# A change to a kernel

A Trainium2 kernel in raw Bass. Each change is traced through the code before it is run; then its result is given, and at the end why.

## The inputs

From the reference program:

~~~python
D_MODEL = 1024
BATCH = 1
SEQ = 1024
DEPTH = 1
DEC_BATCH = 1
DEC_SEQ = 32
PAST_LEN = 1024
CHUNK = 64
D_MIX = D_MODEL
D_RET = D_MIX // 2
H_RET = 4
DK_RET = D_RET // H_RET
DV_RET = DK_RET
D_CONV = D_MIX - D_RET
CONV_W = 3
D_IN = 4 * D_RET + 3 * D_CONV
ROPE_THETA = 10000.0
RMS_EPS = 1e-6
PEER_HEADS = 8
N_KEYS = 128
N_EXPERTS = N_KEYS * N_KEYS
PEER_TOPK = 16
D_KEY = 256
D_KEY_HALF = D_KEY // 2
PEER_BLOCK = 256
kernel_name = "hybrid_retention_shortconv_peer_stream_step"
_drawn_inputs = setup_inputs
def setup_inputs(seed: int = 0) -> dict:
    key = jax.random.key(seed)
    ks = jax.random.split(key, 16)
    nrm = jax.random.normal
    f32 = jnp.float32
    return {
        "x_prompt": nrm(ks[0], (BATCH, SEQ, D_MODEL), f32),
        "x_sample": nrm(ks[1], (DEC_BATCH, DEC_SEQ, D_MODEL), f32),
        "state_ret": nrm(ks[2], (DEPTH, DEC_BATCH, H_RET, DK_RET, DV_RET), f32),
        "state_conv": nrm(ks[3], (DEPTH, DEC_BATCH, CONV_W - 1, D_CONV), f32),
        "norm_mix_g": 1.0 + 0.02 * nrm(ks[4], (DEPTH, D_MODEL), f32),
        "w_in": nrm(ks[5], (DEPTH, D_MODEL, D_IN), f32) * D_MODEL ** -0.5,
        "conv_w": nrm(ks[6], (DEPTH, CONV_W, D_CONV), f32) * CONV_W ** -0.5,
        "w_out": nrm(ks[7], (DEPTH, D_MIX, D_MODEL), f32) * D_MIX ** -0.5,
        "norm_ffn_g": 1.0 + 0.02 * nrm(ks[8], (DEPTH, D_MODEL), f32),
        "peer_wq": nrm(ks[9], (DEPTH, D_MODEL, PEER_HEADS * D_KEY), f32) * D_MODEL ** -0.5,
        "peer_keys1": nrm(ks[10], (DEPTH, PEER_HEADS, N_KEYS, D_KEY_HALF), f32) * D_KEY_HALF ** -0.5,
        "peer_keys2": nrm(ks[11], (DEPTH, PEER_HEADS, N_KEYS, D_KEY_HALF), f32) * D_KEY_HALF ** -0.5,
        "peer_u": nrm(ks[12], (DEPTH, N_EXPERTS, D_MODEL), f32) * D_MODEL ** -0.5,
        "peer_v": nrm(ks[13], (DEPTH, N_EXPERTS, D_MODEL), f32) * PEER_HEADS ** -0.5,
        "norm_final_g": 1.0 + 0.02 * nrm(ks[14], (D_MODEL,), f32),
    }
def setup_inputs(seed=0):
    import zlib
    import numpy as np
    out = dict(_drawn_inputs(seed))
    spreads = {}
    factors = {'norm_ffn_g': 2.89, 'norm_final_g': 2.874}
    for name, (base, spread) in spreads.items():
        noise = np.random.default_rng([zlib.crc32(name.encode()), seed]).standard_normal(out[name].shape)
        drawn = base * np.exp(spread * noise) if base else spread * noise
        out[name] = __import__('jax').numpy.asarray(drawn.astype(out[name].dtype))
    for name, factor in factors.items():
        out[name] = (out[name] * factor).astype(out[name].dtype)
    return out
~~~

## The kernel

This version passes the check below. Parts that the changes do not touch are left out, as marked.

~~~python
from contextlib import ExitStack
import concourse.bass as bass
from concourse import mybir
F32 = mybir.dt.float32
I32 = mybir.dt.int32
U32 = mybir.dt.uint32
ALU = mybir.AluOpType
ACT = mybir.ActivationFunctionType
AX_X = mybir.AxisListType.X
P = 128
D = 1024
KC = D // P
SEQ = 1024
DEC = 32
TOK = SEQ + DEC
TILES = SEQ // P
SAMPLE = TILES
H = 4
RET = H * P
CH = (D - RET) // P
PH = 8
BLK = 2 * PH
NK = 128
TOPK = 16
STEPS = PH * TOPK
QUADS = P // DEC
TOTAL = TILES * STEPS + STEPS // QUADS
RING = 7
BUFFERS = 3
UNIT = 256
# ... lines 31 to 33 left out
LOWEST = -3.0e38
GROUPS = [(0, 1), (2, 3), (4, 5), (6, 7, SAMPLE)]
ORDERS = [(0, 1), (2, 3), (4, 5), (SAMPLE, 6, 7)]
RANK = {t: r for r, t in enumerate(t for order in ORDERS for t in order)}
FIRST = -2 * STEPS
# ... lines 39 to 49 left out
def width(j):
    return sum(rows_of(t) for t in GROUPS[j])
# ... lines 52 to 59 left out
def mix_at(t):
    j = group_of(t)
    if t == 1:
        return 4
    return conv_at(j) + (24 if j in (1, 2) else 4) + MIX_EVERY * place(t)
def out_at(t):
    j = group_of(t)
    return max(mix_at(t) + 22, conv_at(j) + USE_EVERY * CONV_UNITS + 2 + 10 * place(t))
def x_turn_at(t):
    if t < 2:
        return first_use_at(0) - 4 + 16 * t
    return first_use_at(group_of(t)) - 10 + 4 * place(t)
# ... lines 72 to 78 stand in the diff
def x_turn(t):
    return [x[1:] for x in TURNS].index((t, "x"))
def last_turn_at(j):
    return max(x[0] for x in TURNS if group_of(x[1]) == j and x[2] == "xn")
PASSES = [(0, 0, (0,), -130, 4, 0), (0, 1, (0,), -106, 4, 0), (0, 2, (0,), 12, 3, 1), (0, 3, (0,), 22, 2, 1)]
PASSES += [(0, h, (0, 1), 43 + 14 * (h - 4), 3, 0) for h in range(4, PH)]
PASSES += [(0, h, (1,), 96 + 7 * h, 3, 0) for h in range(4)]
for j in range(1, len(GROUPS)):
    PASSES += [(j, h, GROUPS[j], last_turn_at(j) + 5 + 15 * h, 2, 0) for h in range(PH)]
SCORES = [(h, t) for _, h, tiles, *_ in PASSES for t in tiles]
CHOICES = [c for c in SCORES if c[1] != SAMPLE] + [c for c in SCORES if c[1] == SAMPLE]
def score(h, t):
    return SCORES.index((h, t))
def pick(h, t):
    return CHOICES.index((h, t))
# ... lines 94 to 99 left out
def keys_at(h, t):
    n = pass_of(h, t)
    return copy_at(n) + 1 + (3 if t == SAMPLE else 7 * PASSES[n][2].index(t))
def scores_at(h, t):
    return keys_at(h, t) + (1 if PASSES[pass_of(h, t)][4] > 2 else 2)
def choose_at(h, t):
    if (h, t) == (1, 0):
        return 0
    return choose_at(PH - 1, t - 1) + 7 * (h + 1) if t == SAMPLE else scores_at(h, t) + 1
# ... lines 109 to 115 stand in the diff
    return sum(keys_at(h, t) < slot for h, t in SCORES)
def turns_before(slot):
    return sum(x[0] < slot for x in TURNS)
def uses_of(j):
    out = []
# ... lines 121 to 145 left out
def taken_all(j):
    flat = [x[0] for u in USES[:j + 1] for x in u]
    by_act = sum(k in ("ret", "C") for k in flat)
    return by_act, len(flat) - by_act
# ... lines 150 to 169 left out
def layer_kernel(nc, xT, x, w_ret, w_conv, w_out, wq, keysT, uv, g_mix, g_ffn, g_fin, conv_par,
                 ret_state, cos_sin, decay_p, decay_s, edge_p, edge_s, block_decay, ident, sel, iota,
                 y, out_ret_p, out_ret_s, out_conv_p, out_conv_s):
    with ExitStack() as ctx:
        def sb(name, shape, dt=F32):
            return ctx.enter_context(nc.sbuf_tensor(name, shape, dt))
        def sem(name):
            return ctx.enter_context(nc.semaphore(name))
        wide = max(width(j) for j in range(len(GROUPS)))
        ring = sb("ring", [P, RING, 2 * D])
        w_out_sb = sb("w_out_sb", [P, KC, D])
        keys_sb = sb("keys_sb", [P, BLK, NK])
# ... lines 182 to 184 left out
        conv_out = sb("conv_out", [P, CH, wide])
# ... lines 186 to 190 left out
        top_v = sb("top_v", [P, 2, TOPK])
        top_i = sb("top_i", [P, 2, TOPK], U32)
        top_f = sb("top_f", [P, 2, TOPK])
        best_v = sb("best_v", [P, TOPK])
        best_i = sb("best_i", [P, TOPK], U32)
        half_i = sb("half_i", [P, TOPK, 2], U32)
        half_f = sb("half_f", [P, TOPK, 2])
        pick_f = sb("pick_f", [P, TOPK])
        idx = sb("idx", [P, 4, STEPS], I32)
        gate = sb("gate", [P, 4, STEPS])
        reduced = sb("reduced", [P, 2, PH])
        x1 = sb("x1", [P, 2, D])
        xn = sb("xn", [P, 3, D])
        dots = sb("dots", [P, RING])
        weights = sb("weights", [P, RING])
        g_ffn_sb = sb("g_ffn_sb", [P, D])
        g_fin_sb = sb("g_fin_sb", [P, D])
        ident_sb = sb("ident_sb", [P, P])
        iota_sb = sb("iota_sb", [P, TOPK])
# ... lines 210 to 214 left out
        state_p = sb("state_p", [P, H, P])
        state_s = sb("state_s", [P, H, P])
        eps_sb = sb("eps_sb", [P, 1])
# ... lines 218 to 220 left out
        stat = sb("stat", [P, 10])
# ... lines 222 to 228 left out
        pairs = pairs_left[:, 0, :].rearrange("p (i j) -> p i j", i=TOPK)
        left = pairs_left[:, 1, :]
        hot = pairs_left[:, :, :].rearrange("p a b -> p (a b)")
        sum_T = [xn[:, t % 3, :].rearrange("p (k t) -> p k t", k=KC) for t in range(TILES + 1)]
        folded_T = xn[:, 0, 0:KC * DEC].rearrange("p (k t) -> p k t", k=KC)
# ... lines 234 to 245 left out
        def gatedT_of(t):
            return vg_of(t)[:, RET:].rearrange("p (h c) -> p h c", h=H)
        def x1_of(t):
            return x1[:, t % 2, :] if t < SAMPLE else xn_in[:, 0:D]
        def xn_of(t):
            return xn[:, t % 3, :] if t < SAMPLE else xn_in[:, D:2 * D]
# ... lines 252 to 263 left out
        expert_sum = ctx.enter_context(nc.psum_tensor("expert_sum", [P, D], F32))
        x1_ps = ctx.enter_context(nc.psum_tensor("x1_ps", [P, D], F32))
        tp = ctx.enter_context(nc.psum_tensor("tp", [P, 2, 512], F32))
        mm = ctx.enter_context(nc.psum_tensor("mm", [P, 2, 512], F32))
        def bank_of(j, q):
            b = bank_index(j, q)
            return expert_sum[:, (b - 1) * 512:b * 512] if b else mm[:, 1, :]
        def pass_width(n):
# ... lines 272 to 277 stand in the diff
            if w <= 2 * P:
                return qT[:, s * 2 * P:s * 2 * P + w]
            return conv_tmp[:, 0, 0:w] if s else qT[:, 0:w]
        def xnT_of_first():
            return qk_of(0).rearrange("p (k c) -> p k c", k=KC)
        def xnT_of_pass(n):
            j, h, tiles = PASSES[n][:3]
            if tiles == (0,):
                return xnT_of_first()
            at = column(tiles[0])
            return xnT_of_group(j)[:, :, at:at + pass_width(n)]
        consts_in, w_out_in, keys_in, par_in, g_mix_in = (sem("consts_in"), sem("w_out_in"), sem("keys_in"),
# ... lines 290 to 295 stand in the diff
        x_in = [sem("x_in0"), sem("x_in1"), sem("x_in2")]
        cs_in, cs_second_in = sem("cs_in"), sem("cs_second_in")
        state_in = sem("state_in")
        state_out = sem("state_out")
        tails_ready, tails_out = sem("tails_ready"), sem("tails_out")
        x_squared, x_scaled = sem("x_squared"), sem("x_scaled")
        projected, act_took, dve_took = sem("projected"), sem("act_took"), sem("dve_took")
        TAKEN = dict(act=act_took, dve=dve_took)
        silu_done, rotated, qkT_ready, qkT_copied = (sem("silu_done"), sem("rotated"), sem("qkT_ready"),
                                                     sem("qkT_copied"))
        scores_ready, decayed_ready, ret_ready = sem("scores_ready"), sem("decayed_ready"), sem("ret_ready")
        ret_squared, ret_rooted, gated = sem("ret_squared"), sem("ret_rooted"), sem("gated")
        gatedT_ready, gatedT_copied = sem("gatedT_ready"), sem("gatedT_copied")
        wout_done, x1_ready, x1_squared, xn_ready = (sem("wout_done"), sem("x1_ready"), sem("x1_squared"),
                                                     sem("xn_ready"))
        xnT_ready, xnT_copied = sem("xnT_ready"), sem("xnT_copied")
        queried, query_copied, keyed, keyed_copied = (sem("queried"), sem("query_copied"), sem("keyed"),
                                                      sem("keyed_copied"))
        scores_read, exp_in, exp_done, chosen, gate_ready = (sem("scores_read"), sem("exp_in"), sem("exp_done"),
                                                             sem("chosen"), sem("gate_ready"))
# ... lines 316 to 318 left out
        slot_free = sem("slot_free")
        dotted, gelu_done, weighed, scaled = sem("dotted"), sem("gelu_done"), sem("weighed"), sem("scaled")
        sum_started, sum_copied, folded, sum_back = (sem("sum_started"), sem("sum_copied"), sem("folded"),
                                                     sem("sum_back"))
        sum_squared, sum_stat, y_ready = sem("sum_squared"), sem("sum_stat"), sem("y_ready")
# ... lines 324 to 328 left out
        def wait(eng, s, value):
            if value > 0:
                eng.wait_ge(s, value)
# ... lines 332 to 335 left out
        def started(*generators):
            return [[g, FIRST - 1] for g in generators]
        def bc(ap, axis, n):
            ap = ap.unsqueeze(axis)
            shape = list(ap.shape)
            shape[axis] = n
            return ap.broadcast_to(shape)
# ... lines 343 to 353 left out
        def end_of(t):
            return min((t + 1) * STEPS, TOTAL)
# ... lines 356 to 361 left out
        def _(sp):
# ... lines 363 to 459 left out
            programs = started(load_first(), load_stream(), load_consts(),
# ... lines 461 to 467 left out
            for t in range(TILES - 2, TILES + 1):
                y_stored(sp, t)
        @block.gpsimd
        def _(pool):
            for g in range(TOTAL):
                t, k = tile_of(g)
# ... lines 474 to 480 stand in the diff
                else:
                    pool.wait_ge(projected, use_at(0, "ret", g, 1) + 1)
                rows = idx[:, 1 if t == SAMPLE else t % 4, k:k + 1]
                pool.indirect_dma_start(ring[:, g % RING, :], None, uv,
                                        bass.IndirectOffsetOnAxis(ap=rows, axis=0)).then_inc(landed[g % RING], 16)
        @block.scalar
        def _(act):
# ... lines 488 to 490 left out
            act.activation(stat[:, 8:9], eps_sb[:, :], ACT.Sqrt).then_inc(root_table, 1)
            def norm(t):
# ... lines 493 to 502 left out
                act.activation(vg_of(t)[0:n, :], x_of(t)[0:n, :], ACT.Square,
                               accum_out=stat[0:n, 8:9]).then_inc(x_squared, 1)
                act.wait_ge(x_squared, 2 * r + 1)
                act.activation(stat[0:n, 8:9], stat[0:n, 8:9], ACT.Sqrt, bias=eps_sb[0:n, :],
                               scale=1.0 / D).then_inc(x_squared, 1)
            def projection(j):
                for q, (kind, unit, t, slot) in enumerate(USES[j]):
                    if kind not in ("ret", "C"):
                        continue
                    yield slot if slot in range(4) else slot + 4
                    act.wait_ge(projected, USES_BEFORE[j] + q + 1)
                    bank = bank_of(j, q)
                    if kind == "C":
                        if unit:
                            act.wait_ge(dve_took, taken(j, q - 1)[1])
                        act.activation(gate_c[:, 0:width(j)], bank[:, 0:width(j)], ACT.Copy).then_inc(act_took, 1)
                        continue
                    n, at = rows_of(t), (unit % 4) * UNIT
                    if unit in (0, 4):
                        wait(act, x1_ready, GROUPS[j][0])
                        if t == SAMPLE:
                            act.wait_ge(sum_started, 5)
                            y_stored(act, 3)
                    dst = qk_of(t) if unit < 4 else vg_of(t)
                    act.activation(dst[0:n, at:at + UNIT], bank[0:n, 0:UNIT], ACT.Copy).then_inc(act_took, 1)
            def retention(t):
                n, r, j = rows_of(t), RANK[t], group_of(t)
                at = mix_at(t)
                yield at
                act.wait_ge(act_took, taken(j, use_at(j, "ret", RET_UNITS - 1, t))[1])
                g = vg_of(t)[0:n, RET:]
                act.activation(g, g, ACT.Silu).then_inc(silu_done, 1)
                yield at + 5
                for i in range(2):
                    act.wait_ge(qkT_ready, 2 * r + i + 1)
                    act.activation(qkT[:, i * H:(i + 1) * H, 0:n],
                                   tp[:, i, :].rearrange("p (h c) -> p h c", h=H)[:, :, 0:n],
                                   ACT.Copy).then_inc(qkT_copied, 1)
                yield at + 16
                act.wait_ge(ret_squared, r + 1)
                act.activation(stat[0:n, 0:H], stat[0:n, 0:H], ACT.Sqrt, bias=eps_sb[0:n, :],
                               scale=1.0 / P).then_inc(ret_rooted, 1)
                yield at + 20
                act.wait_ge(gatedT_ready, r + 1)
                act.activation(gatedT_of(t)[:, :, 0:n], mm[:, 0, :].rearrange("p (h c) -> p h c", h=H)[:, :, 0:n],
                               ACT.Copy).then_inc(gatedT_copied, 1)
            def out(t):
# ... lines 550 to 555 stand in the diff
                act.activation(xn_of(t)[0:n, :], x1_of(t)[0:n, :], ACT.Square,
                               accum_out=stat[0:n, 4:5]).then_inc(x1_squared, 1)
                act.wait_ge(x1_squared, 2 * r + 1)
                act.activation(stat[0:n, 4:5], stat[0:n, 4:5], ACT.Sqrt, bias=eps_sb[0:n, :],
                               scale=1.0 / D).then_inc(x1_squared, 1)
            def turn_round(c):
                slot, t, of = TURNS[c]
# ... lines 563 to 569 left out
                for i in range(2):
                    yield slot + 2 + i
                    act.wait_ge(xnT_ready, 2 * c + i + 1)
                    act.activation(dst[:, i * 4:(i + 1) * 4, :],
                                   tp[:, i, :].rearrange("p (h c) -> p h c", h=4)[:, :, 0:n],
                                   ACT.Copy).then_inc(xnT_copied, 1)
# ... lines 576 to 584 stand in the diff
                                       ACT.Copy).then_inc(query_copied, 1)
                    else:
                        for s in range(2):
# ... lines 588 to 598 stand in the diff
                for t, first, last in GATES:
                    n = rows_of(t)
                    yield choose_at(last, t) + 6
                    act.wait_ge(exp_in, pick(last, t) + 1)
                    g = gate[0:n, t % 4, first * TOPK:(last + 1) * TOPK]
                    act.activation(g, g, ACT.Exp).then_inc(exp_done, 1)
            def quads():
                yield QUADS_AT
                y_stored(act, 5)
                act.wait_ge(xn_ready, RANK[SAMPLE] + 1)
                for q in range(QUADS):
                    act.activation(xn[q * DEC:(q + 1) * DEC, 2, :], xn_of(SAMPLE)[0:DEC, :],
                                   ACT.Copy).then_inc(quads_xn, 1)
# ... lines 612 to 617 stand in the diff
                yield end_of(t) + 3
                act.wait_ge(sum_back, t + 1)
                act.activation(xn[0:n, t % 3, :], x1_ps[0:n, :], ACT.Square,
                               accum_out=stat[0:n, 6:7]).then_inc(sum_squared, 1)
                act.wait_ge(sum_squared, 2 * t + 1)
                act.activation(stat[0:n, 6:7], stat[0:n, 6:7], ACT.Sqrt, bias=eps_sb[0:n, :],
                               scale=1.0 / D).then_inc(sum_squared, 1)
            programs = started(*[finish(t) for t in range(TILES + 1)],
# ... lines 626 to 652 left out
        def _(pe):
# ... lines 654 to 662 left out
            def projection(j):
                xnj = xn_of_group(j)
                w = width(j)
                for q, (kind, unit, t, slot) in enumerate(USES[j]):
# ... lines 667 to 677 left out
                    if kind == "ret":
# ... lines 679 to 681 left out
                        for k in range(KC):
# ... lines 683 to 685 left out
                            ins = pe.matmul(bank[0:n, 0:UNIT], xnj[:, k, at:at + n], weight[:, k, :],
                                            start=(k == 0), stop=(k == KC - 1))
                    else:
                        if unit == 0:
                            pe.wait_ge(xnT_copied, 2 * x_turn(ORDERS[j][-1]) + 2)
                        if unit % 2 == 0:
                            item = item_in("conv", j, unit // 2).rearrange("p (u k n) -> p u k n", u=2, k=KC)
                        for k in range(KC):
                            yield slot + k // 3
                            ins = pe.matmul(bank[:, 0:w], item[:, unit % 2, k, :], xnj[:, k, :],
                                            start=(k == 0), stop=(k == KC - 1))
                    ins.then_inc(projected, 1)
            def retention(t):
                n, r, j = rows_of(t), RANK[t], group_of(t)
                at = mix_at(t)
# ... lines 701 to 707 stand in the diff
                    for h in range(H):
                        ins = pe.transpose(tp[:, i, h * P:h * P + n], rot[0:n, i * H + h, :], ident_sb[0:n, 0:n])
                    ins.then_inc(qkT_ready, 1)
                yield at + 6
                pe.wait_ge(qkT_copied, 2 * r + 2)
                wait(pe, query_copied, copies_before(at))
                for h in range(H):
                    ins = pe.matmul(mm[0:n, 0, h * P:h * P + n], qkT[:, H + h, 0:n], qkT[:, h, 0:n],
                                    start=True, stop=True)
                ins.then_inc(scores_ready, 1)
# ... lines 718 to 721 left out
                for h in range(H):
# ... lines 723 to 726 left out
                    ins = pe.matmul(tp[:, 1, h * P:(h + 1) * P], k_dec_of(t)[0:n, h, :], v, start=True, stop=True)
                ins.then_inc(ret_ready, 1)
                yield at + 18
                pe.wait_ge(gated, r + 1)
                for h in range(H):
                    ins = pe.transpose(mm[:, 0, h * P:h * P + n], ret_o[0:n, h, :], ident_sb[0:n, 0:n])
                ins.then_inc(gatedT_ready, 1)
            def out(t):
                n, r, j = rows_of(t), RANK[t], group_of(t)
                at = out_at(t)
# ... lines 737 to 744 stand in the diff
                        wait(pe, y_ready, y_before_out(j))
                    lhsT = gatedT_of(t)[:, k, 0:n] if k < H else conv_out[:, k - H, column(t):column(t) + n]
                    for i in range(2):
# ... lines 748 to 753 stand in the diff
                src = x_hat_of(t) if of == "x" else xn_of(t)
# ... lines 755 to 764 stand in the diff
                for i in range(2):
# ... lines 766 to 771 stand in the diff
                    ins.then_inc(xnT_ready, 1)
            def queries():
                for m, (j, h, tiles, slot, pace, _) in enumerate(PASSES):
                    yield slot
                    pe.wait_ge(xnT_copied, 2 * turns_before(slot))
                    if m == 0:
                        pe.wait_ge(keys_in, 16)
                    else:
                        pe.wait_ge(query_copied, copied(m - 1))
                    if j == 0:
                        by_act, by_dve = taken_at(slot)
                        pe.wait_ge(act_took, by_act)
                        pe.wait_ge(dve_took, by_dve)
                    if pass_width(m) > 2 * P:
                        by_act, by_dve = taken_all(j)
                        pe.wait_ge(act_took, by_act)
                        pe.wait_ge(dve_took, by_dve)
                    weight = item_in("wq", m, h).rearrange("p (b k n) -> p b k n", b=2, k=KC)
                    for s in range(2):
                        for k in range(KC):
                            yield slot + (KC * s + k) // pace
# ... lines 793 to 806 stand in the diff
                    for s in range(2):
# ... lines 808 to 829 stand in the diff
            for g in range(TOTAL):
                advance(programs, g)
                t, k = tile_of(g)
                if k == 0:
                    n = rows_of(t)
                    pe.wait_ge(xn_ready, RANK[t] + 1)
                    if t == 0:
                        by_act, by_dve = taken_at(0)
                        pe.wait_ge(act_took, by_act)
                        pe.wait_ge(dve_took, by_dve)
                    wait(pe, sum_copied, t)
                    for c in range(KC):
                        ins = pe.matmul(expert_sum[:, c * P:c * P + n], x1_of(t)[0:n, c * P:(c + 1) * P],
                                        ident_sb[0:n, 0:n], is_transpose=True, start=(c % 4 == 0), stop=False,
                                        skip_group_check=True)
                    ins.then_inc(sum_started, 1)
                pe.wait_ge(scaled, g + 1)
                for c in range(KC):
                    ins = pe.matmul(expert_sum[:, c * P:(c + 1) * P], ring[:, g % RING, D + c * P:D + (c + 1) * P],
                                    ident_sb[:, :], is_transpose=True, start=False, stop=(g + 1 == end_of(t)),
                                    skip_group_check=True)
                ins.then_inc(slot_free, 1)
            for slot in range(TOTAL, LAST + 1):
                advance(programs, slot)
        @block.vector
        def _(dve):
            done = [0]
            def op(ins):
                ins.then_inc(dve_op, 1)
                done[0] += 1
# ... lines 860 to 866 stand in the diff
                yield x_turn_at(t) - 1
                dve.wait_ge(x_squared, 2 * r + 2)
                op(dve.reciprocal(stat[0:n, 9:10], stat[0:n, 8:9]))
                settle()
                for i in range(2):
                    cols = slice(i * D // 2, (i + 1) * D // 2)
                    dve.tensor_scalar(x_hat_of(t)[0:n, cols], x_of(t)[0:n, cols], stat[0:n, 9:10], None,
                                      ALU.mult).then_inc(x_scaled, 1)
                for i in range(2):
# ... lines 876 to 878 left out
                    wait(dve, projected, USES_BEFORE[j])
# ... lines 880 to 931 left out
            def retention(t):
# ... lines 933 to 982 left out
                dve.tensor_reduce(stat[0:n, 0:H], sq, AX_X, ALU.add).then_inc(ret_squared, 1)
# ... lines 984 to 987 left out
                op(dve.tensor_tensor(o, o, bc(stat[0:n, 0:H], 2, P), ALU.mult))
                settle()
                dve.wait_ge(silu_done, r + 1)
                dve.tensor_tensor(o, o, vg_of(t)[0:n, RET:].rearrange("p (h c) -> p h c", h=H),
                                  ALU.mult).then_inc(gated, 1)
            def out(t):
# ... lines 994 to 1007 stand in the diff
                                         ALU.mult, ALU.mult).then_inc(xn_ready, 1)
            def best16(values, indices, s, rest, read=None):
                op(dve.max(values[:, 0:8], s))
                settle()
                op(dve.max_index(indices[:, 0:8], values[:, 0:8], s))
                ins = dve.match_replace(rest, values[:, 0:8], s, LOWEST)
                if read is None:
                    op(ins)
                    settle()
                else:
                    ins.then_inc(scores_read, 1)
                    dve.wait_ge(scores_read, read)
# ... lines 1020 to 1035 stand in the diff
                        op(dve.tensor_single_scalar(tf[:, 0, :], ti[:, 0, :], float(NK), ALU.mult))
                        op(dve.tensor_copy(tf[:, 1, :], ti[:, 1, :]))
                        settle()
                        yield at + 3
                        best16(bv, bi, pairs[0:n].rearrange("p i j -> p (i j)"), left[0:n])
                        settle()
                        yield at + 4
                        dve.tensor_tensor(gate[0:n, t % 4, h * TOPK:(h + 1) * TOPK], bv,
                                          bv[:, 0:1].broadcast_to([n, TOPK]), ALU.subtract).then_inc(exp_in, 1)
# ... lines 1045 to 1060 left out
            def gates():
                for b, (t, first, last) in enumerate(GATES):
                    n, heads = rows_of(t), last - first + 1
                    yield choose_at(last, t) + 8
                    dve.wait_ge(exp_done, b + 1)
                    g = gate[0:n, t % 4, first * TOPK:(last + 1) * TOPK].rearrange("p (h k) -> p h k", k=TOPK)
                    op(dve.tensor_reduce(reduced[0:n, 0, 0:heads], g, AX_X, ALU.add))
                    settle()
                    op(dve.reciprocal(reduced[0:n, 1, 0:heads], reduced[0:n, 0, 0:heads]))
                    settle()
                    dve.tensor_tensor(g, g, bc(reduced[0:n, 1, 0:heads], 2, TOPK), ALU.mult).then_inc(gate_ready, 1)
            def quads():
                yield QUADS_AT
                steps = STEPS // QUADS
                dve.wait_ge(chosen, PH * (TILES + 1))
                dve.wait_ge(gate_ready, len(GATES))
                for q in range(QUADS):
                    rows, cols = slice(q * DEC, (q + 1) * DEC), slice(q * steps, (q + 1) * steps)
                    dve.tensor_copy(idx[rows, 1, 0:steps], idx[0:DEC, SAMPLE % 4, cols]).then_inc(quads_idx, 1)
                    dve.tensor_copy(gate[rows, 1, 0:steps], gate[0:DEC, SAMPLE % 4, cols]).then_inc(quads_gate, 1)
            def finish(t):
# ... lines 1082 to 1091 stand in the diff
                dve.wait_ge(sum_stat, t + 1)
                if t == 0:
                    dve.wait_ge(g_fin_in, 16)
                dve.scalar_tensor_tensor(xn[0:n, t % 3, :], x1_ps[0:n, :], stat[0:n, 7:8], g_fin_sb[0:n, :],
                                         ALU.mult, ALU.mult).then_inc(y_ready, 1)
# ... lines 1097 to 1103 stand in the diff
                t, k = tile_of(g)
                if k == 0:
                    if t == SAMPLE:
                        dve.wait_ge(quads_xn, QUADS)
                    else:
                        dve.wait_ge(xn_ready, RANK[t] + 1)
# ... lines 1110 to 1117 left out
def constants():
    import numpy as np
    f = np.float32
    half = P // 2
# ... lines 1122 to 1126 left out
    scale = P ** -0.5
# ... lines 1128 to 1186 left out
~~~

## The check

Each version is built for the chip and then run in the instruction-level simulator with its race detector on. The run must end, and the outputs must be finite and agree with the reference within bounds. A version can fail by a data race, a semaphore race, a deadlock, NaN or inf, wrong values, a read of memory that it has not written, or a refusal by the build. The simulator fills memory that was never written with NaN and refuses most reads of bytes that still belong to an earlier tile. The race detector takes semaphore waits and drains, with what follows from them, as order. Queue order serves between TensorE's matmuls and transposes, except in the row-tile case below; on another engine it does not order a compute instruction's write after an earlier compute instruction's read, whatever the distance. It also counts as data races, when nothing orders them, two engines on one PSUM bank and 32-partition quadrant, reads included; two matmuls from different row tiles of one tiling mode into one bank and quadrant; and two Pool instructions in which different Q7 cores both read or both write the same 16 partitions, the cores being counted from each operand's start partition. A wait on an engine's compute instruction covers its earlier compute instructions. Most reads of SBUF or PSUM bytes last written under another tensor's name are refused, padding included.

## Change 1, to the kernel above

~~~diff
--- before.py
+++ after.py
@@ -72,7 +72,7 @@
 def residual_stays(t):
     return t < 2 or t in (2, 4)
 TURNS = [(x_turn_at(t), t, "x") for t in RANK]
-TURNS += [(out_at(0) + 14, 0, "first"), (mix_at(1) + 23, 0, "xn"), (out_at(1) + 13, 1, "xn")]
+TURNS += [(out_at(0) + 10, 0, "first"), (mix_at(1) + 23, 0, "xn"), (out_at(1) + 13, 1, "xn")]
 for j in range(1, len(GROUPS)):
     TURNS += [(out_at(ORDERS[j][-1]) + 12 + 3 * place(t), t, "xn") for t in ORDERS[j]]
 TURNS.sort()
@@ -109,7 +109,7 @@
 def passes_before(slot):
     return sum(p[3] < slot for p in PASSES)
 def copies_before(slot):
-    return sum(1 + (width(p[0]) > 2 * P) for p in PASSES if p[3] < slot)
+    return sum(1 + (n == 0 or width(p[0]) > 2 * P) for n, p in enumerate(PASSES) if p[3] < slot)
 def copied(n):
     return copies_before(PASSES[n][3] + 1)
 def scores_before(slot):
@@ -272,6 +272,8 @@
             return sum(rows_of(t) for t in PASSES[n][2])
         def query_bank(n, s):
             w = pass_width(n)
+            if n == 0 and s:
+                return x1_ps[:, 0:w]
             return mm[:, PASSES[n][5], s * 2 * P:s * 2 * P + w] if w <= 2 * P else mm[:, s, 0:w]
         def queryT(n, s):
             w = pass_width(n)
@@ -290,6 +292,10 @@
                                                           sem("par_in"), sem("g_mix_in"))
         ident_in, g_ffn_in, g_fin_in = sem("ident_in"), sem("g_ffn_in"), sem("g_fin_in")
         eps_set, root_table = sem("eps_set"), sem("root_table")
+        state_set, warmed = sem("state_set"), sem("warmed")
+        x1_half, first_squared, xn_half = sem("x1_half"), sem("first_squared"), sem("xn_half")
+        first_keyed, first_read, chosen_first = sem("first_keyed"), sem("first_read"), sem("chosen_first")
+        last_table = sem("last_table")
         x_ahead_in = [sem("x_ahead_in0"), sem("x_ahead_in1"), sem("x_ahead_in2")]
         ret_in = [sem(f"ret_in{u}") for u in range(RING)]
         stream_in = [sem(f"stream_in{b}") for b in range(BUFFERS)]
@@ -474,7 +480,9 @@
                 if t == SAMPLE:
                     if k == 0:
                         pool.wait_ge(quads_idx, QUADS)
-                elif k % TOPK == 0:
+                elif g == 0:
+                    pool.wait_ge(chosen_first, 1)
+                elif k % TOPK == (TOPK // 2 if t == 0 and k < TOPK else 0):
                     pool.wait_ge(chosen, pick(k // TOPK, t) + 1)
                 if g >= RING:
                     pool.wait_ge(slot_free, g - RING + 1)
@@ -550,6 +558,22 @@
                 n, r, j = rows_of(t), RANK[t], group_of(t)
                 at = out_at(t)
                 yield at + 10
+                if r == 0:
+                    half = D // 2
+                    act.wait_ge(x1_half, 1)
+                    act.activation(xn_of(t)[:, 0:half], x1_of(t)[:, 0:half], ACT.Square,
+                                   accum_out=stat[:, 6:7]).then_inc(first_squared, 1)
+                    act.wait_ge(first_squared, 1)
+                    act.activation(stat[:, 7:8], stat[:, 6:7], ACT.Identity, bias=eps_sb[:, :],
+                                   scale=1.0 / D).then_inc(first_squared, 1)
+                    act.wait_ge(x1_ready, 1)
+                    act.activation(xn_of(t)[:, half:], x1_of(t)[:, half:], ACT.Square,
+                                   accum_out=stat[:, 4:5]).then_inc(x1_squared, 1)
+                    act.wait_ge(x1_squared, 1)
+                    act.wait_ge(first_squared, 2)
+                    act.activation(stat[:, 4:5], stat[:, 4:5], ACT.Sqrt, bias=stat[:, 7:8],
+                                   scale=1.0 / D).then_inc(x1_squared, 1)
+                    return
                 act.wait_ge(x1_ready, r + 1)
                 if 3 <= t < SAMPLE:
                     y_stored(act, t - 3)
@@ -576,9 +600,15 @@
             def queries():
                 for m, (j, h, tiles, *_) in enumerate(PASSES):
                     yield copy_at(m)
+                    w = pass_width(m)
+                    if m == 0:
+                        for s in range(2):
+                            act.wait_ge(queried, s + 1)
+                            act.activation(queryT(m, s), query_bank(m, s), ACT.Copy).then_inc(query_copied, 1)
+                        continue
                     act.wait_ge(queried, 2 * (m + 1))
-                    wait(act, keyed, score(h, tiles[0]))
-                    w = pass_width(m)
+                    act.wait_ge(first_keyed, 2)
+                    wait(act, keyed, score(h, tiles[0]) - 1)
                     if w <= 2 * P:
                         act.activation(qT[:, :].rearrange("p (s c) -> p s c", s=2)[:, :, 0:w],
                                        mm[:, PASSES[m][5], :].rearrange("p (s c) -> p s c", s=2)[:, :, 0:w],
@@ -588,11 +618,13 @@
                             act.activation(queryT(m, s), query_bank(m, s), ACT.Copy).then_inc(query_copied, 1)
             def score_copies():
                 for c, (h, t) in enumerate(SCORES):
+                    if c == 0:
+                        continue
                     n = rows_of(t)
                     yield scores_at(h, t)
-                    act.wait_ge(keyed, c + 1)
+                    act.wait_ge(keyed, c)
                     if t < SAMPLE:
-                        wait(act, scores_read, pick(h, t))
+                        wait(act, scores_read, pick(h, t) - 1)
                     act.activation(scores_of(t, h)[0:n, :, :], tp[0:n, c % 2, 0:2 * NK].rearrange("p (s k) -> p s k", s=2),
                                    ACT.Copy).then_inc(keyed_copied, 1)
             def exponentials():
@@ -612,6 +644,17 @@
             def finish(t):
                 n = rows_of(t)
                 yield end_of(t)
+                if t == SAMPLE:
+                    act.activation(stat[:, 8:9], eps_sb[:, :], ACT.Sqrt).then_inc(last_table, 1)
+                    yield end_of(t) + 3
+                    act.wait_ge(last_table, 1)
+                    act.wait_ge(sum_back, t + 1)
+                    act.activation(xn[0:n, t % 3, :], x1_ps[0:n, :], ACT.Square,
+                                   accum_out=stat[0:n, 6:7]).then_inc(sum_squared, 1)
+                    act.wait_ge(sum_squared, 2 * t + 1)
+                    act.activation(stat[0:n, 6:7], stat[0:n, 6:7], ACT.Sqrt, bias=eps_sb[0:n, :],
+                                   scale=1.0 / D).then_inc(sum_squared, 1)
+                    return
                 act.wait_ge(slot_free, end_of(t))
                 act.activation(sum_T[t][:, :, :], expert_sum[:, :].rearrange("p (k t) -> p k t", k=KC),
                                ACT.Copy).then_inc(sum_copied, 1)
@@ -701,7 +744,7 @@
                 yield at + 3
                 if r == 0:
                     pe.wait_ge(consts_in, 16 * len(CONSTS))
-                wait(pe, keyed_copied, scores_before(at))
+                scores_left_tp(scores_before(at))
                 wait(pe, xnT_copied, 2 * turns_before(at))
                 pe.wait_ge(rotated, r + 1)
                 for i in range(2):
@@ -737,8 +780,6 @@
                 for k in range(KC):
                     yield at + k
                     if k == 0:
-                        if r == 0:
-                            pe.wait_ge(w_out_in, 16)
                         pe.wait_ge(gatedT_copied, r + 1)
                         pe.wait_ge(dve_took, taken_all(j)[1])
                         wait(pe, x1_ready, r)
@@ -748,6 +789,17 @@
                         ins = pe.matmul(x1_ps[0:n, i * 512:(i + 1) * 512], lhsT,
                                         w_out_sb[:, k, i * 512:(i + 1) * 512], start=(k == 0), stop=(k == KC - 1))
                 ins.then_inc(wout_done, 1)
+            def first_out():
+                yield out_at(0)
+                pe.wait_ge(w_out_in, 16)
+                pe.wait_ge(gatedT_copied, 1)
+                pe.wait_ge(dve_took, taken_all(0)[1])
+                for i in range(2):
+                    for k in range(KC):
+                        lhsT = gatedT_of(0)[:, k, :] if k < H else conv_out[:, k - H, 0:P]
+                        ins = pe.matmul(x1_ps[:, i * 512:(i + 1) * 512], lhsT,
+                                        w_out_sb[:, k, i * 512:(i + 1) * 512], start=(k == 0), stop=(k == KC - 1))
+                    ins.then_inc(wout_done, 1)
             def turn_round(c):
                 slot, t, of = TURNS[c]
                 n = rows_of(t)
@@ -755,10 +807,10 @@
                 yield slot
                 if c == 0:
                     pe.wait_ge(ident_in, 16)
-                if of != "x":
+                if of == "xn":
                     pe.wait_ge(xn_ready, RANK[t] + 1)
                 wait(pe, xnT_copied, 2 * c)
-                wait(pe, keyed_copied, scores_before(slot))
+                scores_left_tp(scores_before(slot))
                 retained = [r for t0, r in RANK.items() if mix_at(t0) + 15 <= slot]
                 if retained:
                     pe.wait_ge(ret_squared, max(retained) + 1)
@@ -766,6 +818,8 @@
                     yield slot + i
                     if of == "x":
                         pe.wait_ge(x_scaled, 2 * RANK[t] + i + 1)
+                    if of == "first":
+                        pe.wait_ge(xn_ready if i else xn_half, 1)
                     for k in range(4 * i, 4 * i + 4):
                         ins = pe.transpose(tp[:, i, k % 4 * P:k % 4 * P + n], src[0:n, k * P:(k + 1) * P],
                                            ident_sb[0:n, 0:n])
@@ -793,14 +847,24 @@
                             ins = pe.matmul(query_bank(m, s), weight[:, s, k, :], xnT_of_pass(m)[:, k, :],
                                             start=(k == 0), stop=(k == KC - 1))
                         ins.then_inc(queried, 1)
+            def scores_left_tp(n):
+                if n:
+                    pe.wait_ge(first_read, 2)
+                wait(pe, keyed_copied, n - 1)
             def scoring():
                 for c, (h, t) in enumerate(SCORES):
                     n, m = rows_of(t), pass_of(h, t)
                     yield keys_at(h, t)
+                    if c == 0:
+                        pe.wait_ge(xnT_copied, 2 * turns_before(keys_at(h, t)))
+                        for s in range(2):
+                            pe.wait_ge(query_copied, s + 1)
+                            pe.matmul(tp[:, s, 0:NK], queryT(m, s), keys_sb[:, s, :],
+                                      start=True, stop=True).then_inc(first_keyed, 1)
+                        continue
                     pe.wait_ge(query_copied, copied(m))
                     pe.wait_ge(xnT_copied, 2 * turns_before(keys_at(h, t)))
-                    if c >= 2:
-                        pe.wait_ge(keyed_copied, c - 1)
+                    scores_left_tp(max(c - 1, 1))
                     retained = [r for t0, r in RANK.items() if mix_at(t0) + 15 <= keys_at(h, t)]
                     pe.wait_ge(ret_squared, max(retained) + 1)
                     at = column(t) - column(PASSES[m][2][0])
@@ -808,22 +872,29 @@
                         ins = pe.matmul(tp[0:n, c % 2, s * NK:(s + 1) * NK], queryT(m, s)[:, at:at + n],
                                         keys_sb[:, 2 * h + s, :], start=True, stop=True)
                     ins.then_inc(keyed, 1)
+            def warm_up():
+                yield FIRST
+                pe.wait_ge(state_set, 1)
+                for i in range(6):
+                    ins = pe.matmul(tp[:, 1, :], state_p[:, 0, :], state_p[:, :, :].rearrange("p h c -> p (h c)"),
+                                    start=True, stop=True)
+                ins.then_inc(warmed, 1)
             def back(t):
                 n = rows_of(t)
                 yield end_of(t) + 1
-                pe.wait_ge(sum_copied, t + 1)
+                if t < SAMPLE:
+                    pe.wait_ge(sum_copied, t + 1)
                 pe.wait_ge(x1_ready, x1_before_back(t))
                 wait(pe, y_ready, t)
-                total_T = sum_T[t]
-                if t == SAMPLE:
-                    pe.wait_ge(folded, 1)
-                    total_T = folded_T
+                total_T = sum_T[t] if t < SAMPLE else folded_T
                 for c in range(KC):
+                    if t == SAMPLE and c % 4 == 0:
+                        pe.wait_ge(folded, c // 4 + 1)
                     ins = pe.transpose(x1_ps[0:n, c * P:(c + 1) * P], total_T[:, c, :], ident_sb[:, :])
                 ins.then_inc(sum_back, 1)
-            programs = started(*[back(t) for t in range(TILES + 1)],
-                               *[projection(j) for j in range(4)],
-                               *[stage(t) for t in RANK for stage in (retention, out)],
+            programs = started(warm_up(), *[back(t) for t in range(TILES + 1)],
+                               *[projection(j) for j in range(4)], *[retention(t) for t in RANK],
+                               first_out(), *[out(t) for t in RANK if t],
                                *[turn_round(c) for c in range(len(TURNS))], queries(), scoring())
             for slot in range(FIRST, 0):
                 advance(programs, slot)
@@ -860,7 +931,7 @@
             def settle():
                 dve.wait_ge(dve_op, done[0])
             dve.memset(eps_sb[:, :], EPS).then_inc(eps_set, 1)
-            op(dve.memset(state_p[:, :, :], 0.0))
+            dve.memset(state_p[:, :, :], 0.0).then_inc(state_set, 1)
             op(dve.memset(new_tail[:, :, 0, :], 0.0))
             def norm(t):
                 n, r, j, c = rows_of(t), RANK[t], group_of(t), x_turn(t)
@@ -994,14 +1065,29 @@
                 n, r, j = rows_of(t), RANK[t], group_of(t)
                 at = out_at(t)
                 yield at + 9
-                dve.wait_ge(wout_done, r + 1)
+                if r == 0:
+                    x1t = x1_of(t)
+                    for i in range(2):
+                        cols = slice(i * D // 2, (i + 1) * D // 2)
+                        dve.wait_ge(wout_done, i + 1)
+                        dve.tensor_tensor(x1t[:, cols], x1t[:, cols], x1_ps[:, cols],
+                                          ALU.add).then_inc(x1_ready if i else x1_half, 1)
+                    yield at + 11
+                    dve.wait_ge(x1_squared, 2)
+                    op(dve.reciprocal(stat[:, 5:6], stat[:, 4:5]))
+                    settle()
+                    dve.wait_ge(g_ffn_in, 16)
+                    for i in range(2):
+                        cols = slice(i * D // 2, (i + 1) * D // 2)
+                        dve.scalar_tensor_tensor(xn_of(t)[:, cols], x1t[:, cols], stat[:, 5:6], g_ffn_sb[:, cols],
+                                                 ALU.mult, ALU.mult).then_inc(xn_ready if i else xn_half, 1)
+                    return
+                dve.wait_ge(wout_done, r + 2)
                 dve.wait_ge(x_in[2 if t == SAMPLE else t % 2], 16 if t == SAMPLE else 16 * (t // 2 + 1))
                 x1t = x1_of(t)[0:n, :]
                 dve.tensor_tensor(x1t, x1t, x1_ps[0:n, :], ALU.add).then_inc(x1_ready, 1)
                 yield at + 11
                 dve.wait_ge(x1_squared, 2 * r + 2)
-                if r == 0:
-                    dve.wait_ge(g_ffn_in, 16)
                 op(dve.reciprocal(stat[0:n, 5:6], stat[0:n, 4:5]))
                 settle()
                 dve.scalar_tensor_tensor(xn_of(t)[0:n, :], x1t, stat[0:n, 5:6], g_ffn_sb[0:n, :],
@@ -1020,16 +1106,62 @@
                 op(dve.max(values[:, 8:16], rest))
                 settle()
                 op(dve.max_index(indices[:, 8:16], values[:, 8:16], rest))
+            def first_choice():
+                yield choose_at(0, 0)
+                for s in range(2):
+                    dve.wait_ge(first_keyed, s + 1)
+                    values, scored, rest = top_v[:, s, :], tp[:, s, 0:NK], left[:, s * NK:(s + 1) * NK]
+                    op(dve.max(values[:, 0:8], scored))
+                    settle()
+                    op(dve.max_index(top_i[:, s, 0:8], values[:, 0:8], scored))
+                    dve.match_replace(rest, values[:, 0:8], scored, LOWEST).then_inc(first_read, 1)
+                    dve.wait_ge(first_read, s + 1)
+                    op(dve.max(values[:, 8:16], rest))
+                    settle()
+                    op(dve.max_index(top_i[:, s, 8:16], values[:, 8:16], rest))
+                settle()
+                op(dve.tensor_tensor(pairs, bc(top_v[:, 0, :], 2, TOPK), bc(top_v[:, 1, :], 1, TOPK), ALU.add))
+                op(dve.tensor_single_scalar(top_f[:, 0, :], top_i[:, 0, :], float(NK), ALU.mult))
+                op(dve.tensor_copy(top_f[:, 1, :], top_i[:, 1, :]))
+                settle()
+                half = TOPK // 2
+                for e in range(2):
+                    part = slice(e * half, (e + 1) * half)
+                    source = left if e else pairs.rearrange("p i j -> p (i j)")
+                    work = pairs.rearrange("p i j -> p (i j)") if e else left
+                    if e:
+                        op(dve.match_replace(left, best_v[:, 0:8], pairs.rearrange("p i j -> p (i j)"), LOWEST))
+                        settle()
+                    op(dve.max(best_v[:, part], source))
+                    settle()
+                    op(dve.max_index(best_i[:, part], best_v[:, part], source))
+                    settle()
+                    op(dve.tensor_single_scalar(half_i[:, part, 0], best_i[:, part], 4, ALU.logical_shift_right))
+                    op(dve.tensor_single_scalar(half_i[:, part, 1], best_i[:, part], 15, ALU.bitwise_and))
+                    settle()
+                    op(dve.tensor_copy(half_f[:, part, :], half_i[:, part, :]))
+                    settle()
+                    op(dve.tensor_tensor(work.rearrange("p (a b) -> p a b", b=TOPK), bc(iota_sb[:, :], 1, 2 * half),
+                                         bc(half_f[:, part, :].rearrange("p k s -> p (k s)"), 2, TOPK), ALU.is_equal))
+                    settle()
+                    work4 = work.rearrange("p (k s b) -> p k s b", k=half, s=2)
+                    op(dve.tensor_tensor(work4, work4, bc(top_f[:, :, :], 1, half), ALU.mult))
+                    settle()
+                    op(dve.tensor_reduce(pick_f[:, part], work.rearrange("p (k b) -> p k b", k=half), AX_X, ALU.add))
+                    settle()
+                    dve.tensor_copy(idx[:, 0, part], pick_f[:, part]).then_inc(chosen if e else chosen_first, 1)
+                dve.tensor_tensor(gate[:, 0, 0:TOPK], best_v[:, :], best_v[:, 0:1].broadcast_to([P, TOPK]),
+                                  ALU.subtract).then_inc(exp_in, 1)
             def choices():
-                for h, t in CHOICES:
+                for h, t in CHOICES[1:]:
                         n, c, at = rows_of(t), score(h, t), choose_at(h, t)
                         tv, ti, tf, bv, bi = top_v[0:n], top_i[0:n], top_f[0:n], best_v[0:n], best_i[0:n]
                         for s in range(2):
                             yield at + s
                             if s == 0:
-                                dve.wait_ge(keyed_copied, c + 1)
+                                dve.wait_ge(keyed_copied, c)
                             best16(tv[:, s, :], ti[:, s, :], scores_of(t, h)[0:n, s, :], left[0:n, s * NK:(s + 1) * NK],
-                                   pick(h, t) + 1 if s and t < SAMPLE else None)
+                                   pick(h, t) if s and t < SAMPLE else None)
                         yield at + 2
                         settle()
                         op(dve.tensor_tensor(pairs[0:n], bc(tv[:, 0, :], 2, TOPK), bc(tv[:, 1, :], 1, TOPK), ALU.add))
@@ -1082,10 +1214,11 @@
                 n = rows_of(t)
                 if t == SAMPLE:
                     yield end_of(t) + 1
-                    dve.wait_ge(sum_copied, t + 1)
+                    dve.wait_ge(slot_free, end_of(t))
                     y_stored(dve, 6)
-                    sums = sum_T[t][:, :, :].rearrange("p k (q i) -> p k i q", q=QUADS)
-                    dve.tensor_reduce(folded_T[:, :, :], sums, AX_X, ALU.add).then_inc(folded, 1)
+                    for i in range(2):
+                        sums = expert_sum[:, i * 512:(i + 1) * 512].rearrange("p (k q i) -> p k i q", k=4, q=QUADS)
+                        dve.tensor_reduce(folded_T[:, i * 4:(i + 1) * 4, :], sums, AX_X, ALU.add).then_inc(folded, 1)
                 yield end_of(t) + 5
                 dve.wait_ge(sum_squared, 2 * t + 2)
                 dve.reciprocal(stat[0:n, 7:8], stat[0:n, 6:7]).then_inc(sum_stat, 1)
@@ -1097,7 +1230,7 @@
             programs = started(*[finish(t) for t in range(TILES + 1)],
                                *[norm(t) for t in RANK], *[conv(j) for j in range(4)],
                                *[stage(t) for t in RANK for stage in (retention, out)],
-                               choices(), gates(), quads())
+                               first_choice(), choices(), gates(), quads())
             for slot in range(FIRST, 0):
                 advance(programs, slot)
             for g in range(TOTAL):
~~~

### Trace

1. Hunks in order.
- `TURNS`: the "first" turn moves to `out_at(0) + 10`.
- `copies_before`: pass 0 counts two `query_copied` increments.
- `query_bank(0, 1)` becomes `x1_ps[:, 0:w]`, bank 0 of `x1_ps`.
- Nine new semaphores.
- Pool: g = 0 waits on `chosen_first`; the wait on `chosen` for head 0 of tile 0 moves to k = 8.
- ACT `out(0)`: two half squares, `stat` columns 6, 7, 4.
- ACT `queries`, `score_copies`: pass 0 copied per half; score 0 not copied; `keyed` and `scores_read` waits lowered by one.
- ACT `finish(SAMPLE)`: a dummy Sqrt into `stat[:, 8:9]`; the copy of `expert_sum` and its `slot_free` wait go.
- PE: `scores_left_tp`, `first_out`, split "first" turn, score 0 into `tp[:, s, 0:NK]`, `warm_up` into `tp[:, 1, :]`, `back(SAMPLE)` waits on `folded` 1 and 2.
- DVE: `state_set`, split `out(0)`, `first_choice`, lowered counts in `choices`, `finish(SAMPLE)` reduces from `expert_sum`.

2. Semaphore counts. `first_out` raises `wout_done` twice, so rank r ends at r + 2, which DVE `out` waits for. Score c ≥ 1 makes the c-th increment of `keyed` and of `keyed_copied`; the waits read `c`. `scores_left_tp(max(c - 1, 1))` waits for `keyed_copied` ≥ 0, 0, 1 at c = 1, 2, 3; c = 3 reuses `tp[:, 1]` after copy 1, which is increment 1. For t < `SAMPLE`, choice p ≥ 1 makes increment p of `scores_read`; ACT waits for p − 1. `copied(0)` = 2, `copied(1)` = 3 for `width(0)` = 256. `exp_in` and `chosen` keep one increment per choice. The counts agree.

3. Does `x1_ps` suffer a bank conflict? It is [128, 1024] fp32: columns 0:512 are one bank, 512:1024 the next. DVE reads bank 0 after `wout_done` ≥ 1 while PE writes bank 1. Pass 0 then writes bank 0: it waits on `xnT_copied`, which follows the "first" turn, `xn_ready` ≥ 1 and so both DVE adds, provided that turn counts in `turns_before(-130)`; `conv_at` is left out. PE `out(1)` overwrites the bank after `gatedT_copied` ≥ 2, an ACT increment from slot `mix_at(1) + 20` = 24, issued after the pass 0 copy; a wait on an instruction covers the earlier ones. Ordered.

4. ACT `out(0)`. `stat[:, 6:7]` is written, waited for by `first_squared` ≥ 1, and `stat[:, 7:8]` becomes s0/D + eps. The Sqrt gives sqrt(s1/D + s0/D + eps) after `x1_squared` ≥ 1 and `first_squared` ≥ 2: the right value. DVE overwrites both halves of `xn_of(0)` after `x1_squared` ≥ 2. `finish(0)` reuses columns 6 and 7 behind `sum_back` ≥ 1, which descends from `xn_ready`. No gap.

5. `warm_up`. `state_p` is written by the memset, and `state_set` ≥ 1 orders the read. The output is 512 fp32 columns, one bank. The first turn's transposes into `tp` follow in TensorE queue order with full 128 rows, which the check accepts. The memset has left the `dve_op` count; later DVE readers of `state_p` are in left-out lines, and any `settle()` on the following `new_tail` memset covers it. The later DVE write of `state_p` follows `ret_ready`, a PE increment after the warm-up.

6. `finish(SAMPLE)`. TOTAL = 8·128 + 32 = 1056. DVE waits for `slot_free` ≥ 1056, then reads each bank of `expert_sum` as 4·32·4 = 512 columns; one PSUM input, legal. `folded_T` lies in `xn[:, 0]`, freed by `y_stored(dve, 6)`. ACT writes `xn[0:32, 2]` after `sum_back` ≥ 9, which follows `folded` ≥ 2 and `slot_free`. The `stat[:, 8:9]` write comes after every `norm`, whose reciprocal feeds `x_scaled` and the PE chain that ACT has waited on. These close.

7. `first_choice`, the s loop. Bank s of `tp` is read after `first_keyed` ≥ s + 1, while PE writes only the other bank. `max`, `settle`, `max_index`, then `match_replace` with `first_read`; the wait on `first_read` covers `max_index`. `left` is `pairs_left[:, 1, :]`, 256 wide, so `rest` is 0:128 and 128:256. The final `settle()` orders all reads of `left`. PE reuses `tp` only after `first_read` ≥ 2.

8. The e loop, e = 0. `source` = `pairs`, `work` = `left`, part 0:8. `half_f[:, 0:8, :]` gives 16 values, `work` is 16 × 16 = 256 elements, and `work4` is [8, 2, 16]. Each step ends in `settle()` up to the reduce into `pick_f[:, 0:8]`. The copy to `idx[:, 0, 0:8]` increments `chosen_first`. Pool reads k = 0..7 after it, and k = 8 waits for `chosen` ≥ `pick(0, 0) + 1` = 1.

9. e = 1. `match_replace` writes `left`; the last read of `left`, the reduce, was settled. `source` = `left`, `work` = `pairs`, whose read by `match_replace` was settled. Every write goes to part 8:16, disjoint from the unsettled copy, which the next `settle()` covers anyway. The iteration ends with `dve.tensor_copy(idx[:, 0, 8:16], ...)` on `chosen`.

10. The tail. After the loop stands `dve.tensor_tensor(gate[:, 0, 0:TOPK], best_v[:, :], ...).then_inc(exp_in, 1)`. It reads `best_v` and increments `exp_in`, not `dve_op`. Is that read ordered before the next write of `best_v`? The next write is in `choices` for `CHOICES[1]` = (1, 0), `at` = 0: at slot 3 `best16(bv, ...)` runs `dve.max(values[:, 0:8], s)`. Before that, at slots 0 to 2, `best16` issues `op(dve.max(...))` and `settle()`, a wait on a DVE instruction issued later than the subtract, which covers it. The same wait covers the copy from `pick_f`. The first write of choice 1, `top_v[:, 0, 0:8]`, follows reads settled in step 7's aftermath (`pairs` add, then `settle()`). No write after an unordered read here.

11. ACT query copies at m = 1. The write to `qT` must follow PE's reads in score 0: `act.wait_ge(first_keyed, 2)` supplies that, and `keyed` ≥ `score − 1` serves later passes. PE pass 1 writes `mm[:, 0]` after `query_copied` ≥ 2.

12. Deadlock? PE in score 0 blocks on `query_copied` 1 and 2, from ACT at `copy_at(0)`, one slot earlier. The "first" turn at `out_at(0) + 10` blocks PE on `xn_half`, from DVE slot +11, which needs ACT slot +10 and DVE slot +9; these need only `first_out`, issued earlier on PE. Whether ACT or DVE hold another wait on later PE work between those slots depends on `conv_at` and `USES`, which are left out. `scores_left_tp` waits on `first_read` only once `keys_at(0, 0)` lies before the slot. The DVE wait on `slot_free` ≥ 1056 at slot 1057 needs only work already issued.

13. One removed wait in DVE `out(0)`: the early branch returns before `dve.wait_ge(x_in[...], ...)`, yet it reads and writes `x1[:, 0]`, loaded by DMA. `residual_stays(0)` is true, which suggests `x_of(0)` is that same buffer; then ACT `norm(0)` waits for the load and `wout_done` descends from it. `x_of` and the loads are left out, so no fault follows from the printed lines.

14. Weighing. No printed line gives a certain fault. The riskiest new accesses are the PSUM reads in `first_choice`, closed by `first_keyed` and `pe.wait_ge(first_read, 2)`, and the borrowed `x1_ps` bank, closed by `gatedT_copied`. Open are the dropped `x_in` wait and the slot order, both resting on omitted lines, and whether the builder accepts PSUM sources for `max_index` and `match_replace`. A pass is the likeliest outcome, a data race the next.

Verdict before the run: it passes the check (chance of passing: 66 in 100).

### Result

The version passed the check. It also gave the right result on a Trainium2 chip.

## Why change 1 passed

A near version failed with a data race:

~~~text
PsumBankConflict: PSUM bank conflict (core 0): Activation READ(mm) and the earlier PE WRITE(mm) both use PSUM bank 6, partitions 0-31, and nothing orders them: the earlier instruction is PE instruction #258 and engine Activation is only synchronized with PE instructions through #250.
Prior Instruction I-12256 :  PE Matmult out=[dt.float32@mm_set+256:[[1024, 128], [1, 128]]] in=[dt.float32@qkvg_set+896:[[4096, 128], [1, 128]], dt.float32@stream_set+3968:[[6144, 128], [1, 128]]] start_tensor_calc=False stop_tensor_calc=True tile_size=(128, 128) tile_position=(0, 0)  update:S[queried]++1
[cut]
~~~

From that version to this one:

~~~diff
--- before.py
+++ after.py
@@ -273,4 +273,6 @@
         def query_bank(n, s):
             w = pass_width(n)
+            if n == 0 and s:
+                return x1_ps[:, 0:w]
             return mm[:, PASSES[n][5], s * 2 * P:s * 2 * P + w] if w <= 2 * P else mm[:, s, 0:w]
         def queryT(n, s):
~~~

The tightest place is pass 0 of `queries`. ACT now copies each half on its own: `act.wait_ge(queried, s + 1)`, so the copy of half 0 starts while PE still accumulates half 1. The rule, stated in the check and in the Trainium skill, "PSUM — Partial Sum Buffer": two engines on one bank and 32-partition quadrant collide, even at disjoint columns.

The added lines `if n == 0 and s: return x1_ps[:, 0:w]` send half 1 to another tensor's bank, leaving `mm[:, 0, 0:128]` to ACT alone.

Without them half 1 goes to `mm[:, 0, 256:384]`, the bank that holds half 0. The message shows this: the prior instruction I-12256 writes `mm_set+256`, 128 columns, has `stop_tensor_calc=True` and updates `queried`, so it ends half 1. ACT was synchronized through PE #250 and the write is #258, a gap of 8 = `KC` matmuls. The read's own line is cut from the message, but that gap fits the s = 0 copy of pass 0, which waits only for `queried` ≥ 1, and pass 0 is the only pass that the differing lines touch. In the kernel before the change both halves shared that bank safely, because ACT waited with `act.wait_ge(queried, 2 * (m + 1))`.

The borrowed bank is safe on both sides: pass 0 waits on `xnT_copied`, behind DVE's adds, and `out(1)` waits on `gatedT_copied`, an ACT increment issued after the copy.

The trace in hindsight. The forecast was right, but the trace missed why the `query_bank` line exists: step 3 checked the borrowed `x1_ps` bank against DVE's adds and `out(1)`, and never asked whether the copy under `queried` ≥ 1 shares a bank with half 1's matmuls. Steps 2, 3 and 7 carried the pass. One clause of step 9 is too wide: "Every write goes to part 8:16" holds for `best_v`, `best_i`, `half_i`, `half_f`, `pick_f` and `idx`, while `left` and `pairs` are written whole, each behind a `settle()`. Steps 3, 5, 12 and 13 rested on left-out lines; step 13 guessed at `x_of(0)`. The result settles the dropped `x_in` wait (no race reported), the slot order (no deadlock) and the PSUM sources for `max_index` and `match_replace` (built, and right on the chip).

To carry over. When one wait on a whole matmul result is split into a wait per half, work out the PSUM bank of each half: the early reader must not share a bank and quadrant with the half TensorE is still writing. A bank borrowed for that purpose needs an ordering against its earlier readers and its next writer.
